# A change to a kernel

A Trainium2 kernel in raw Bass. Each change is traced through the code before it is run; then its result is given, and at the end why.

## The inputs

From the reference program:

~~~python
D_MODEL = 1024
BATCH = 1
SEQ = 256
DEPTH = 1
GDN_HEADS = 8
GDN_DK = 128
GDN_DV = 128
GDN_CONV = 4
GDN_CHUNK = 64
NSA_HEADS = 8
NSA_GROUPS = 2
NSA_DH = 128
CMP_BLOCK = 32
CMP_STRIDE = 16
CMP_HIDDEN = 256
SEL_BLOCK = 64
SEL_TOPN = 16
WINDOW = 512
NSA_Q_BLOCK = 32
FORCE_BONUS = 1000.0
REL_BUCKETS = 32
REL_MAX_DIST = 1024
FFN_HIDDEN = ((8 * D_MODEL + 3 * 256 - 1) // (3 * 256)) * 256
NORM_EPS = 1e-6
GDN_QK_W = GDN_HEADS * GDN_DK
GDN_V_W = GDN_HEADS * GDN_DV
NSA_W = NSA_HEADS * NSA_DH
NSA_KV_W = NSA_GROUPS * NSA_DH
IN_SPLITS = (GDN_QK_W, GDN_QK_W, GDN_V_W, GDN_V_W, GDN_HEADS, GDN_HEADS,
             NSA_W, 6 * NSA_KV_W, 3 * NSA_HEADS, 2 * D_MODEL)
IN_WIDTH = sum(IN_SPLITS)
kernel_name = "hybrid_gdn_nsa_gated_merge_swiglu"
_drawn_inputs = setup_inputs
def setup_inputs(seed: int = 0) -> dict:
    key = jax.random.key(seed)
    ks = jax.random.split(key, 21)
    L = DEPTH
    f32 = jnp.float32
    def nrm(k, shape, scale):
        return jax.random.normal(k, shape, f32) * scale
    dt = jnp.exp(jax.random.uniform(ks[5], (L, GDN_HEADS), f32, math.log(1e-3), math.log(1e-1)))
    return {
        "x": nrm(ks[0], (BATCH, SEQ, D_MODEL), 1.0),
        "norm1_w": 1.0 + nrm(ks[1], (L, D_MODEL), 0.02),
        "w_in": nrm(ks[2], (L, D_MODEL, IN_WIDTH), D_MODEL ** -0.5),
        "conv_w": nrm(ks[3], (L, GDN_CONV, 2 * GDN_QK_W + GDN_V_W), GDN_CONV ** -0.5),
        "a_log": jnp.log(jax.random.uniform(ks[4], (L, GDN_HEADS), f32, 1.0, 16.0)),
        "dt_bias": dt + jnp.log(-jnp.expm1(-dt)),
        "gdn_norm_w": 1.0 + nrm(ks[6], (L, GDN_DV), 0.02),
        "cmp_pe": nrm(ks[7], (L, 2, CMP_BLOCK, NSA_DH), 0.02),
        "cmp_w1": nrm(ks[8], (L, 2, CMP_BLOCK * NSA_DH, CMP_HIDDEN), (CMP_BLOCK * NSA_DH) ** -0.5),
        "cmp_w2": nrm(ks[9], (L, 2, CMP_HIDDEN, NSA_DH), CMP_HIDDEN ** -0.5),
        "q_norm_w": 1.0 + nrm(ks[10], (L, NSA_DH), 0.02),
        "k_norm_w": 1.0 + nrm(ks[11], (L, 3, NSA_DH), 0.02),
        "rel_bias": nrm(ks[12], (REL_BUCKETS, NSA_HEADS), 0.5),
        "w_proj_a": nrm(ks[13], (L, GDN_V_W, D_MODEL), GDN_V_W ** -0.5),
        "w_proj_b": nrm(ks[14], (L, NSA_W, D_MODEL), NSA_W ** -0.5),
        "w_out": nrm(ks[15], (L, D_MODEL, D_MODEL), D_MODEL ** -0.5),
        "norm2_w": 1.0 + nrm(ks[16], (L, D_MODEL), 0.02),
        "w_gate": nrm(ks[17], (L, D_MODEL, FFN_HIDDEN), D_MODEL ** -0.5),
        "w_up": nrm(ks[18], (L, D_MODEL, FFN_HIDDEN), D_MODEL ** -0.5),
        "w_down": nrm(ks[19], (L, FFN_HIDDEN, D_MODEL), FFN_HIDDEN ** -0.5),
    }
def setup_inputs(seed=0):
    import zlib
    import numpy as np
    out = dict(_drawn_inputs(seed))
    spreads = {}
    factors = {'norm1_w': 4.28,
     'gdn_norm_w': 8.0,
     'cmp_pe': 43.521,
     'q_norm_w': 8.0,
     'k_norm_w': 8.0,
     'norm2_w': 13.517,
     'rel_bias': 4.98}
    for name, (base, spread) in spreads.items():
        noise = np.random.default_rng([zlib.crc32(name.encode()), seed]).standard_normal(out[name].shape)
        drawn = base * np.exp(spread * noise) if base else spread * noise
        out[name] = jnp.asarray(drawn.astype(out[name].dtype))
    for name, factor in factors.items():
        out[name] = (out[name] * factor).astype(out[name].dtype)
    return out
~~~

## The kernel

This version passes the check below. Parts that the changes do not touch are left out, as marked.

~~~python
import math
from contextlib import ExitStack
import concourse.bass as bass
import numpy as np
from concourse import mybir
D_MODEL, SEQ = 1024, 256
HEADS, DH = 8, 128
GROUPS = 2
CMP_BLOCK, CMP_STRIDE, CMP_HIDDEN = 32, 16, 256
NCMP = SEQ // CMP_STRIDE - CMP_BLOCK // CMP_STRIDE + 1
CONV = 4
REL_BUCKETS, REL_MAX_DIST = 32, 1024
FFN = ((8 * D_MODEL + 3 * 256 - 1) // (3 * 256)) * 256
EPS = 1e-6
P = 128
TT = SEQ // P
KT = D_MODEL // P
CW = 256
LEVELS = int(math.log2(P))
NEG = -1e30
GQ, GK, GV, GZ = (i * D_MODEL for i in range(4))
GA = 4 * D_MODEL
NQ = GA + 2 * HEADS
NKV = NQ + D_MODEL
KV_W = GROUPS * DH
# ... lines 26 to 47 left out
AT = {k: n for n, k in enumerate(CHUNKS)}
# ... lines 49 to 56 left out
BANK_USE, COPY_NO, BANK_USER = {}, {}, []
# ... lines 58 to 60 left out
    elif _k not in NO_BANK:
# ... lines 62 to 76 left out
SUB = 16
NSUB = P // SUB
FIRST_LEVEL = int(math.log2(SUB))
# ... lines 80 to 83 left out
NB = 4
GRING = 3
# ... lines 86 to 90 left out
def bucket_runs():
    d = np.arange(SEQ)
    exact = REL_BUCKETS // 2
    large = exact + (np.log(np.maximum(d, 1).astype(np.float32) / np.float32(exact)) / np.float32(math.log(REL_MAX_DIST / exact))
                     * np.float32(REL_BUCKETS - exact)).astype(np.int32)
    bucket = np.where(d < exact, d, np.minimum(large, REL_BUCKETS - 1))
    return [(int(r), int(np.flatnonzero(bucket == r)[0]), int((bucket == r).sum())) for r in np.unique(bucket)]
UNITS = [(h, t) for h in range(HEADS) for t in range(TT)]
# ... lines 99 to 113 left out
TAIL = range(AT["gz", 2], AT["pa", 3])
# ... lines 115 to 117 left out
def slot_splits(n):
    if n - 1 in TAIL:
        return []
    if n in EARLY_SPLIT:
# ... lines 122 to 130 stand in the diff
FIRST_HALF_OUT = {(AT["gz", 3], 0)} | {(n, 1) for n in range(len(CHUNKS)) if is_wide(n) and CHUNKS[n][1] % 2 and CHUNKS[n] != ("gz", 3)}
def slot_misc(n, half):
    return [m for m, where in MISC_SLOTS.items() if where == (n, half)]
OUT_PIECES = [(0, slice(0, 512)), (0, slice(512, 1024)), (1, slice(0, 512)), (1, slice(512, 768)), (1, slice(768, 1024))]
# ... lines 135 to 140 left out
def hybrid_block(nc, x, norm1_w, w_in, conv_w, a_log, dt_bias, gdn_norm_w, cmp_pe, cmp_w1, cmp_w2,
                 q_norm_w, k_norm_w, rel_bias, w_proj_a, w_proj_b, w_out, norm2_w, w_gate, w_up, w_down,
                 c_ident, c_upper, c_levels, c_rowvalid, bias_rows, sub_a, sub_d, sub_dt, out):
    f32, f32r, i32, u8 = mybir.dt.float32, mybir.dt.float32r, mybir.dt.int32, mybir.dt.uint8
    ALU, ACT, AX = mybir.AluOpType, mybir.ActivationFunctionType, mybir.AxisListType
    ctx = ExitStack()
    with ctx:
        KB = 1024
        base = 16512
        cursor = [base]
        def at(name, addr, shape, dt=f32):
            return nc.alloc_sbuf_tensor_at(name, shape, dt, offset=addr)
# ... lines 153 to 156 left out
        def own(name, shape, dt=f32):
            n = int(np.prod(shape[1:])) * (1 if dt == u8 else 4)
            return at(name, take(n), shape, dt)
# ... lines 160 to 165 left out
        yb_at = take(16 * KB)
# ... lines 167 to 171 left out
        pcT = at("pcT", yb_at + 9 * KB, [P, 2 * TT, P])
# ... lines 173 to 175 left out
        def ar(i, name, shape=(P, 16, P), dt=f32, off=0):
            return at(name, arena + i * 8 * KB + off, list(shape), dt)
# ... lines 178 to 208 left out
        nqT = own("nqT", [P, HEADS, SEQ])
# ... lines 210 to 212 left out
        sc_at = take(4 * KB)
# ... lines 214 to 216 left out
        pt = [at(f"pt{i}", pt_at + i * 2 * KB, [P, 4, P]) for i in range(2)]
        sc.append(ar(1, "sc2", (P, 2, SEQ)))
        cmp2 = at("cmp2", pt_at + 2 * KB, [P, 2, 2, DH])
        hid = at("hid", pt_at, [P, 2, 2, 32])
        hid_tok = at("hid_tok", pt_at + KB, [P, CW])
        rows_a = at("rows_a", sc_at, [CONV * 24, P])
        rows_b = at("rows_b", sc_at + 512, [NROWS, P])
        wsm = at("wsm", sc_at + KB, [P, KT, NSMALL])
        wsm_hi = at("wsm_hi", pt_at, [P, KT, NSMALL], f32r)
        wsm_lo = at("wsm_lo", pt_at + 1280, [P, KT, NSMALL], f32r)
# ... lines 227 to 239 stand in the diff
        rowvalid = own("rowvalid", [P, 1])
        par = own("par", [P, 2, HEADS])
        col_names = ("g", "gc", "gl", "eg", "beta", "nbeta", "kf", "rk", "rq", "rn", "ss", "of", "t0", "t1", "t2")
        col_all = own("cols", [P, len(col_names), HEADS, TT])
        col = {n: col_all[:, j] for j, n in enumerate(col_names)}
        two = lambda n: col_all[:, col_names.index(n):col_names.index(n) + 2].rearrange("p a h t -> p (a h t)")
        gates = own("gates", [P, TT, 3 * HEADS])
        ksum = own("ksum", [P, 8])
# ... lines 248 to 254 left out
        ps = [ctx.enter_context(nc.psum_tensor(f"ps{i}", [P, 512], f32)) for i in range(8)]
        stream_ps = ps[0:2]
        first_ps = [ps[0][:, 0:SEQ], ps[6][:, 0:SEQ]]
        gdn_ps = ps[2:5]
        log_ps, pt_ps, pv_ps = ps[5], ps[6], ps[7]
        def sem(name):
            return ctx.enter_context(nc.semaphore(name))
# ... lines 262 to 274 left out
        n1_in, bias_far, bias_set = sem("n1_in"), sem("bias_far"), sem("bias_set")
        vec_in, ident_in, const_in, levels_in, small_in, misc_in = sem("vec_in"), sem("ident_in"), sem("const_in"), sem("levels_in"), sem("small_in"), sem("misc_in")
# ... lines 277 to 280 left out
        dve_step, act_step = sem("dve_step"), sem("act_step")
# ... lines 282 to 287 left out
        g_out = [sem(f"g_out{i}") for i in range(GRING)]
        et_ready, kf_ready, ss_ready, on_ready = (sem(n) for n in (
            "et_ready", "kf_ready", "ss_ready", "on_ready"))
        o_scaled = sem("o_scaled")
        sub_out, sub_in, solved, sub_back, diag_in = (sem(n) for n in (
# ... lines 293 to 299 stand in the diff
        key_copied, key_in, key_n = sem("key_copied"), sem("key_in"), sem("key_n")
        flat_done = sem("flat_done")
        m_pe, m_out = sem("m_pe"), sem("m_out")
        hid_raw, hid_mm, hid_th, hid_done, pc_s, pc_e = (sem(n) for n in ("hid_raw", "hid_mm", "hid_th", "hid_done", "pc_s", "pc_e"))
        l_mm, s_done, e_done, p_done, t_mm, t_out, v_mm, v_out = (sem(n) for n in (
            "l_mm", "s_done", "e_done", "p_done", "t_mm", "t_out", "v_mm", "v_out"))
# ... lines 306 to 319 left out
        def wait_bank(eng, n, t=0):
# ... lines 321 to 334 left out
            else:
                eng.wait_ge({"gz": zs_done, "pa": pa_done, "pb": pb_read, "wo": x1_done}[kind], i + part + 1)
        def gu_banks(i):
            first = 2 * (i % 2)
            return (ps[first + 1], ps[first]) if BANK_USE[AT["wo", 3]] % 2 == 0 else (ps[first], ps[first + 1])
        def chunk_source(n):
            kind, i = CHUNKS[n]
            wide = lambda w, c: w.rearrange("(k p) n -> p k n", p=P)[:, :, c:c + CW]
            first = {"gk": GK, "gq": GQ, "gv": GV, "gz": GZ, "nq": NQ, "kc": NKV, "vc": NKV + KV_W, "sv": NKV + 2 * KV_W,
# ... lines 344 to 365 left out
        def wait_use(eng, name, b):
            u = stage_use(name, b)
            eng.wait_ge(g_out[u % GRING], u // GRING + 1)
# ... lines 369 to 388 left out
        def _(sp):
# ... lines 390 to 417 left out
            sp.dma_start(wsm[:, :, 0:2 * HEADS], wi[:, :, GA:GA + 2 * HEADS]).then_inc(small_in, 16)
            sp.dma_start(wsm[:, :, 2 * HEADS:], wi[:, :, NGATE:NGATE + 3 * HEADS]).then_inc(small_in, 16)
            for n in range(4, len(CHUNKS)):
                load_chunk(n)
                if n == AT["gv", 2]:
                    sp.wait_ge(rows_cum, 1)
                    sp.dma_start(bass.AP(sub_a.tensor, 0, [[P, HEADS * TT], [1, P]]), gc_rows[:]).then_inc(rows_stored, 16)
                if n == AT["gv", 3]:
                    sp.wait_ge(rows_stored, 16)
                    sp.dma_start(ET[:], bass.AP(sub_a.tensor, 0, [[0, P], [P, HEADS * TT], [1, P]])).then_inc(rows_in, 16)
# ... lines 428 to 432 left out
        def _(pool):
# ... lines 434 to 447 left out
            pool.dma_start(rel_heads[:], rel_bias).then_inc(misc_in, 16)
            pool.dma_start(rowvalid[:], c_rowvalid).then_inc(misc_in, 16)
            pool.dma_start(par[:, 0, :], a_log[0:1, :].to_broadcast([P, HEADS])).then_inc(misc_in, 16)
            pool.dma_start(par[:, 1, :], dt_bias[0:1, :].to_broadcast([P, HEADS])).then_inc(misc_in, 16)
            for k in range(8):
                pool.wait_ge(conv_done, k + 1)
                if k == 4:
                    pool.wait_ge(csum_mm, 1)
# ... lines 456 to 466 stand in the diff
                nc.gpsimd.tensor_tensor(problems(ET, b), problems(ET, b), upper[:].unsqueeze(1).to_broadcast([P, 4, P]), ALU.mult).then_inc(et_masked, 1)
            pool.wait_ge(flat_zero, 1)
            pool.wait_ge(copied, COPY_NO[AT["kc", 0]] + 1)
            for r in range(2):
                for g in range(GROUPS):
                    dst, src, e = window(0, r, g)
                    nc.gpsimd.tensor_tensor(dst, src, e, ALU.add).then_inc(flat_done, 1)
# ... lines 474 to 483 left out
            rows = lambda t, s: t[s * SUB:(s + 1) * SUB, :, s * SUB:(s + 1) * SUB]
            cells = lambda d, s: bass.AP(d.tensor, s * 16 * SUB * SUB, [[SUB, SUB], [SUB * SUB, 16], [1, SUB]])
            for b in range(NB):
                wait_use(pool, "gram", b)
            for s in range(NSUB):
                pool.dma_start(cells(sub_a, s), rows(ATb, s)).then_inc(sub_out, 16)
# ... lines 490 to 495 stand in the diff
            pool.wait_ge(solved, 1)
            pool.dma_start(sub_d, sub_t[:]).then_inc(sub_back, 16)
            pool.wait_ge(solved, 2)
# ... lines 499 to 501 left out
            for s in range(NSUB):
                pool.dma_start(rows(Db, s), cells(sub_d, s)).then_inc(diag_in, 16)
                pool.dma_start(rows(DTb, s), cells(sub_dt, s)).then_inc(diag_in, 16)
            pool.wait_ge(bias_far, 1)
            pool.wait_ge(bias_set, 1)
            pool.dma_start(bias_rows, bias_v[:].unsqueeze(1).to_broadcast([HEADS, 32, 384])).then_inc(bias_out, 16)
            pool.wait_ge(bias_out, 16)
# ... lines 509 to 516 stand in the diff
                pool.wait_ge(o_scaled, b + 1)
                pool.wait_ge(zs_done, 2 if b < NB // 2 else 4)
                o = problems(kT, b).rearrange("p (h t) c -> p h t c", t=TT)
                z = zs[:].rearrange("p t (h c) -> p h t c", c=P)[:, 2 * b:2 * b + 2]
                nc.gpsimd.tensor_tensor(o, o, z, ALU.mult).then_inc(on_ready, 1)
            for b in range(NB):
                scale_o(b)
        @block.scalar
        def _(act):
            count = [0]
            def link(ins):
                count[0] += 1
                ins.then_inc(act_step, 1)
                act.wait_ge(act_step, count[0])
            act.dma_start(rows_b[ROW_N1:ROW_N1 + KT, :], norm1_w[0].rearrange("(k p) -> k p", p=P)).then_inc(n1_in, 16)
            def split_hi_halves(n):
# ... lines 533 to 535 left out
                nc.scalar.activation(w_hi[n % NSPL][:, 0:KT // 2, :], raw[n][:, 0:KT // 2, :], ACT.Copy).then_inc(early_hi, 1)
                act.wait_ge(raw_in[n], 16)
                nc.scalar.activation(w_hi[n % NSPL][:, KT // 2:, :], raw[n][:, KT // 2:, :], ACT.Copy).then_inc(hi_done, 1)
            def split_hi(n):
# ... lines 540 to 548 left out
                nc.scalar.activation(w_hi[s % NSPL][:], raw[RAW_OF[n]][:], ACT.Copy).then_inc(hi_done, 1)
# ... lines 550 to 558 left out
            nc.scalar.activation(xn_sb[:, 0, 512:], x_sb[:, 0, 512:], ACT.Copy, scale=scol["x"][:, 2:3]).then_inc(xn_late, 1)
            act.wait_ge(pre_pe, 1)
            nc.scalar.activation(cols_b[:, ROW_N1:ROW_N1 + KT], ps[7][:, P + ROW_N1:P + ROW_N1 + KT], ACT.Copy).then_inc(n1_cols, 1)
            act.wait_ge(raw_first, 16)
            nc.scalar.activation(w_hi[0][:, 0:2, :], raw[0][:, 0:2, :], ACT.Copy).then_inc(first_hi, 1)
# ... lines 564 to 597 left out
            def evacuate(n, steps="ab"):
# ... lines 599 to 618 left out
                bank = stream_ps[u % 2][:].rearrange("p (a c) -> p a c", a=2)
                act.wait_ge(half_done, 2 * n + 2)
                if kind in ("gk", "gq", "gv"):
# ... lines 622 to 629 left out
                    for a in range(2):
# ... lines 631 to 633 left out
                        ins = nc.scalar.activation(cacc[k % 2][:, a, :], part, ACT.Copy, scale=tap(k, a, CONV - 1))
# ... lines 635 to 638 left out
            def evacuate_wide(n, t):
                kind, i = CHUNKS[n]
                j = i - 1 + t
                if kind == "nq":
                    act.wait_ge(half_done, 2 * n + 1 + t)
                    bank = stream_ps[(BANK_USE[n] + t) % 2]
# ... lines 645 to 653 left out
                if kind in ("sv", "wv"):
                    act.wait_ge(half_done, 2 * n + 1 + t)
                    bank = stream_ps[(BANK_USE[n] + t) % 2]
                    a, values = (0, vs) if kind == "sv" else (1, vw)
# ... lines 658 to 709 left out
            def row_differences(b):
                act.wait_ge(rows_in, 16)
                act.wait_ge(cols_ready, 2)
                for q in range(4):
                    ins = nc.scalar.activation(problems(ET, b)[:, q, :], problems(ET, b)[:, q, :], ACT.Relu, scale=-1.0, bias=pcol("gc", b)[:, q:q + 1])
                ins.then_inc(rows_diff, 1)
            def gdn(name, blocks):
                for b in blocks:
                    u = stage_use(name, b)
                    bank, done = gdn_ps[u % GRING], g_out[u % GRING]
                    b4 = bank[:].rearrange("p (q c) -> p q c", q=4)
                    if name == "knT" or name[0] in "XT":
# ... lines 722 to 724 left out
                        nc.scalar.activation(problems(dst, b)[:, :, c], b4[:, :, c], ACT.Copy).then_inc(done, 1)
                    elif name == "w0":
                        act.wait_ge(g_mm, u + 1)
                        link(nc.scalar.activation(problems(AXb, b)[:, 0:4:2, :], b4[:, 0:2, :], ACT.Copy))
                        nc.scalar.activation(problems(Db, b)[:, 1:4:2, :], b4[:, 2:4, :], ACT.Copy, scale=-1.0).then_inc(done, 1)
                    elif name == "v1":
                        act.wait_ge(g_mm, u + 1)
                        link(nc.scalar.activation(problems(AXb, b)[:, 1:4:2, :], b4[:, 0:2, :], ACT.Copy))
                        for hh in range(2):
                            h = 2 * b + hh
                            ins = nc.scalar.activation(problems(Db, b)[:, 2 * hh + 1, :], b4[:, 2 + hh, :], ACT.Copy,
# ... lines 736 to 738 left out
                            else:
                                ins.then_inc(done, 1)
                    elif name == "o1":
                        act.wait_ge(done, u // GRING + 1)
                        nc.scalar.activation(problems(kn, b), problems(kT, b), ACT.Square).then_inc(ss_ready, 1)
            def misc(m):
                if m in (TURN_KS, TURN_KW):
                    act.wait_ge(m_pe, m + 1)
                    j = 0 if m == TURN_KS else 1
                    dst = (ksT, kwT)[j][:].rearrange("p g (t c) -> p t g c", t=TT)
                    nc.scalar.activation(dst, log_ps[:].rearrange("p (t g c) -> p t g c", t=TT, g=GROUPS), ACT.Copy,
                                         scale=wk[:, 1 + j:2 + j]).then_inc(m_out, 1)
                elif m == TURN_KC:
                    act.wait_ge(m_pe, m + 1)
                    act.wait_ge(ones_set, 3)
                    nc.scalar.activation(kcT[:, :, 0:NCMP], log_ps[:, 0:32].rearrange("p (g c) -> p g c", g=GROUPS)[:, :, 0:NCMP],
# ... lines 755 to 768 stand in the diff
                elif m == TURN_PC:
                    act.wait_ge(m_pe, m + 1)
                    nc.scalar.activation(pcT[:], log_ps[:].rearrange("p (a c) -> p a c", a=2 * TT), ACT.Copy).then_inc(m_out, 1)
# ... lines 772 to 774 left out
            def unit(i):
                if i < len(UNITS):
# ... lines 777 to 783 left out
                if 2 <= i < len(UNITS) + 2:
# ... lines 785 to 790 left out
                    nc.scalar.activation(pt[j % 2][:, 0:nb, :], pt_ps[:].rearrange("p (a c) -> p a c", a=4)[:, 0:nb, :], ACT.Copy).then_inc(t_out, 1)
                if i >= 3:
# ... lines 793 to 795 left out
                    nc.scalar.activation(nqT[:, h, t * P:(t + 1) * P], pv_ps[:, 0:P], ACT.Copy).then_inc(v_out, 1)
# ... lines 797 to 801 left out
            for n in range(len(CHUNKS) + 1):
# ... lines 803 to 836 left out
                if n in (6, 10):
                    act.wait_ge(csum_mm, 1 if n == 6 else 2)
                    nc.scalar.activation(csum[:], ps[5][:], ACT.Copy).then_inc(csum_out, 1)
                for half in range(2):
# ... lines 841 to 849 left out
                    if n - 1 in (AT["cmpk", 3], AT["cmpv", 3]) and half == 0:
                        act.wait_ge(half_done, 2 * n)
                        nc.scalar.activation(hid_tok[:], ps[6][:, 0:CW], ACT.Copy).then_inc(hid_raw, 1)
# ... lines 853 to 861 left out
                    for b in SPLIT_YA.get((n, half), []):
                        u = stage_use("ot", b)
                        act.wait_ge(g_mm, u + 1)
                        nc.scalar.activation(ya_hi[:, 2 * b:2 * b + 2, :].rearrange("p k c -> p (k c)"), gdn_ps[u % GRING][:], ACT.Copy,
# ... lines 866 to 868 left out
                    for i in slot_units(n, half):
                        unit(i)
                if n == AT["pa", 0]:
# ... lines 872 to 879 stand in the diff
            count = [0]
            def link(ins):
                count[0] += 1
                ins.then_inc(dve_step, 1)
                dve.wait_ge(dve_step, count[0])
            def split_lo_halves(n):
                for k, split, parts, done in ((slice(0, KT // 2), early_hi, n, early_lo), (slice(KT // 2, KT), hi_done, n + 1, lo_done)):
# ... lines 887 to 993 left out
            def conv(k):
                dve.wait_ge(copied, k + 1)
                step = [0, 0]
                for j in range(CONV - 1):
                    for a in range(2):
# ... lines 999 to 1001 left out
                        ins = nc.vector.scalar_tensor_tensor(acc, src[:, a, j:j + SEQ], tap(k, a, j), acc, ALU.mult, ALU.add)
                        if (j, a) == (CONV - 2, 1):
                            ins.then_inc(conv_acc, 1)
                        else:
                            count[0] += 1
                            step[a] = count[0]
                            ins.then_inc(dve_step, 1)
# ... lines 1009 to 1012 left out
            def gdn(name, blocks):
                for b in blocks:
                    u = stage_use(name, b)
                    bank, done = gdn_ps[u % GRING], g_out[u % GRING]
# ... lines 1017 to 1028 left out
                    elif name == "kq":
                        nc.vector.tensor_tensor(problems(ET, b), b4, problems(ET, b), ALU.mult).then_inc(done, 1)
                    elif name[0] in "YZ":
                        l = int(name[1:])
# ... lines 1033 to 1039 stand in the diff
                        nc.vector.tensor_tensor(problems(kT, b)[:, 0:4:2, :], b4[:, 2:4, :],
                                                pcol("rq", b)[:, 0:4:2].unsqueeze(2).to_broadcast([P, 2, P]), ALU.mult).then_inc(done, 1)
                    elif name == "o1":
                        for hh in range(2):
                            q = 2 * hh + 1
                            ins = nc.vector.scalar_tensor_tensor(problems(kT, b)[:, q, :], b4[:, hh, :], pcol("rq", b)[:, q:q + 1],
                                                                 problems(Db, b)[:, q, :], ALU.mult, ALU.add)
                        ins.then_inc(done, 1)
            def output_sums():
                for b in range(NB):
                    dve.wait_ge(ss_ready, b + 1)
                    ins = nc.vector.tensor_reduce(pcol("ss", b), problems(kn, b), AX.X, ALU.add)
# ... lines 1052 to 1056 left out
            def solve_diagonal(part):
# ... lines 1058 to 1069 left out
                for n in (4, 8)[part:part + 1]:
                    firsts = range(0, SUB, 2 * n)
                    low = lambda f: f * down + n * SUB
                    for left in (sub_m, sub_t):
                        for j, f in enumerate(firsts):
# ... lines 1075 to 1077 left out
                            ins = nc.vector.tensor_tensor(view(sub_x, j * n ** 3, (n * n, n), (n, n), (1, n)), view(left, lo, (r, n), (0, n), (c, n)),
                                                          view(sub_t, ro, (0, n), (1, n), (SUB, n)), ALU.mult)
                        link(ins)
                        for j, f in enumerate(firsts):
                            ins = nc.vector.tensor_reduce(view(sub_t, low(f), (SUB, n), (1, n)), view(sub_x, j * n ** 3, (n * n, n), (n, n), (1, n)),
                                                          AX.X, ALU.add)
                        if n == 8 and left is sub_t:
                            ins.then_inc(solved, 1)
# ... lines 1086 to 1090 left out
            def keys(j):
# ... lines 1092 to 1095 left out
                nc.vector.tensor_tensor(key_tok[:, j, :, :], key_tok[:, j, :, :],
                                        scol["c"][:, 4 * j:4 * j + 4].unsqueeze(2).to_broadcast([P, 4, DH]), ALU.mult).then_inc(key_n, 1)
            def flatten():
                dve.wait_ge(copied, COPY_NO[AT["vc", 0]] + 1)
                dve.wait_ge(half_done, 2 * AT["cmpk", 3] + 2)
                for r in range(2):
                    for g in range(GROUPS):
                        dst, src, e = window(1, r, g)
                        nc.vector.tensor_tensor(dst, src, e, ALU.add).then_inc(flat_done, 1)
# ... lines 1105 to 1109 left out
            def misc(m):
                if m == W2_K:
                    dve.wait_ge(m_pe, m + 1)
# ... lines 1113 to 1118 left out
                    nc.vector.tensor_tensor(kc[:], kc[:], scol["d"][0:NCMP, 4:6].unsqueeze(2).to_broadcast([NCMP, GROUPS, DH]), ALU.mult).then_inc(m_out, 1)
                elif m == TURN_LC:
                    dve.wait_ge(m_pe, m + 1)
# ... lines 1122 to 1124 left out
                    valid = pc[:, :, :, 0:NCMP]
                    link(nc.vector.memset(pc[:], NEG))
                    for b in range(2 * TT):
                        a, t = b // TT, b % TT
                        k = NCMP if t else (P - CMP_BLOCK) // CMP_STRIDE + 1
                        first = P * (1 - t) + CMP_BLOCK - 1
                        link(nc.vector.tensor_tensor(pc[:, b, :, 0:k], lg[:, b, :, 0:k], of_head(col["rn"], a, t).unsqueeze(2).to_broadcast([P, 4, k]), ALU.mult))
                        link(nc.vector.tensor_tensor(pc[:, b, :, 0:k], pc[:, b, :, 0:k],
# ... lines 1133 to 1138 stand in the diff
                    link(nc.vector.tensor_reduce(pcs[:], valid, AX.X, ALU.add))
                    link(nc.vector.reciprocal(pcs[:], pcs[:]))
                    by_t = pcs[:].rearrange("p (a t) c -> p t a c", t=TT)
                    link(nc.vector.tensor_scalar(by_t[:, 0], by_t[:, 0], rowvalid[:], None, ALU.mult))
                    g0 = gates[:].rearrange("p t (c a b) -> p t a c b", a=2, b=3)
                    for t in range(TT):
                        ins = nc.vector.tensor_tensor(by_t[:, t], by_t[:, t], g0[:, t, :, :, 0], ALU.mult)
                    link(ins)
                    nc.vector.tensor_tensor(valid, valid, pcs[:].unsqueeze(3).to_broadcast([P, 2 * TT, 4, NCMP]), ALU.mult).then_inc(m_out, 1)
            def unit(i):
# ... lines 1149 to 1159 left out
                if 1 <= i <= len(UNITS):
# ... lines 1161 to 1166 left out
                    nc.vector.tensor_tensor(scol["fac"][:, c2], scol["fac"][:, c2], gates[:, t, 3 * h + 1:3 * h + 3], ALU.mult).then_inc(fac_ready, 1)
                    dve.wait_ge(fac_ready, j + 1)
                    nc.vector.tensor_tensor(sc[j % 3][:, :, 0:w], sc[j % 3][:, :, 0:w], scol["fac"][:, c2].unsqueeze(2).to_broadcast([P, 2, w]),
                                            ALU.mult).then_inc(p_done, 1)
            def evacuate(n, steps="ab"):
                kind, i = CHUNKS[n]
                if kind == "gu" and "a" in steps:
                    dve.wait_ge(gside, i + 1)
                    link(nc.vector.tensor_tensor(gsum[i % 2][:], gsum[i % 2][:], gu_banks(i)[0][:, 0:SEQ], ALU.add))
                    if i == 0:
                        dve.wait_ge(uside, i + 1)
                        nc.vector.tensor_tensor(usum[i % 2][:], usum[i % 2][:], gu_banks(i)[1][:, 0:SEQ], ALU.add).then_inc(usum_done, 1)
                        dve.wait_ge(rows_out, 1)
                    nc.vector.tensor_tensor(gsum[i % 2][:], gsum[i % 2][:], rstd_rows[:], ALU.mult).then_inc(gsum_done, 1)
                    if i > 0:
                        dve.wait_ge(uside, i + 1)
                        nc.vector.tensor_tensor(usum[i % 2][:], usum[i % 2][:], gu_banks(i)[1][:, 0:SEQ], ALU.add).then_inc(usum_done, 1)
# ... lines 1184 to 1196 left out
                bank = stream_ps[u % 2][:].rearrange("p (a c) -> p a c", a=2)
# ... lines 1198 to 1201 left out
            def evacuate_wide(n, t):
                kind, i = CHUNKS[n]
                j = i - 1 + t
                bank = stream_ps[(BANK_USE[n] + t) % 2][:]
# ... lines 1206 to 1237 left out
            for n in range(len(CHUNKS) + 1):
# ... lines 1239 to 1283 left out
                for half in range(2):
# ... lines 1285 to 1316 left out
                        softmax_c()
                    for b in SPLIT_YA.get((n, half), []):
                        dve.wait_ge(ya_hi_done, b + 1)
# ... lines 1320 to 1327 stand in the diff
                        split_lo(n + 2)
                    if (n, half) == (AT["gz", 3], 1):
                        output_sums()
# ... lines 1331 to 1336 stand in the diff
            for i, (t, c) in enumerate(OUT_PIECES):
                if i < 3:
                    dve.wait_ge(dn_last, i + 1)
                else:
                    dve.wait_ge(half_done, 2 * len(CHUNKS))
                bank = ps[4 + 2 * t + c.start // 512][:, c.start % 512:(c.stop - 1) % 512 + 1]
                nc.vector.scalar_tensor_tensor(out_sb[:, t, c], bank, scol["x"][:, 4 + t:5 + t], x1[:, t, c], ALU.mult, ALU.add).then_inc(fin, 1)
        @block.tensor
        def _(pe):
# ... lines 1346 to 1396 left out
            def half_chunk(n, half):
# ... lines 1398 to 1468 left out
                elif is_wide(n):
                    w4 = [w[:].rearrange("p k c -> p (k c)").rearrange("p (k c) -> p k c", k=KT // 2) for w in (hi, lo)]
                    bank = stream_ps[(BANK_USE[n] + half) % 2][:]
# ... lines 1472 to 1480 left out
                else:
                    bank = stream_ps[BANK_USE[n] % 2][:, half * SEQ:(half + 1) * SEQ]
# ... lines 1483 to 1545 left out
            def gdn(name, blocks):
                for b in blocks:
# ... lines 1548 to 1590 left out
                    elif name == "w0":
                        wait_use(pe, f"Z{LEVELS - 1}", b)
# ... lines 1593 to 1617 left out
            def turn_q(p):
# ... lines 1619 to 1622 left out
                for c in range(2):
                    if p == 1:
                        pe.wait_ge(nq_out, c + 1)
                    for q in range(4):
                        h, t = 2 * c + q // 2, q % 2
                        last = transpose(gdn_ps[c][:, q * P:(q + 1) * P], nq_tok[p][:, t, h * P:(h + 1) * P])
                    last.then_inc(nq_turned, 1)
            def turn_o(b):
                u = stage_use("ot", b)
                if b == GRING:
                    pe.wait_ge(ya_lo_done, 1)
# ... lines 1634 to 1639 stand in the diff
            def misc(m):
                if m >= 1:
                    pe.wait_ge(m_out, m)
                if m in (TURN_KS, TURN_KW):
                    j = 0 if m == TURN_KS else 1
# ... lines 1645 to 1647 left out
                elif m == W2_K:
                    pe.wait_ge(hid_done, 1)
                    pe.wait_ge(cmp2_in, 16)
                    for g in range(GROUPS):
                        for a in range(2):
                            last = pe.matmul(log_ps[0:NCMP, g * DH:(g + 1) * DH], hid[:, 0, a, g * 16:g * 16 + NCMP], cmp2[:, 0, a, :],
                                             start=(a == 0), stop=(a == 1))
                elif m == W2_V:
                    pe.wait_ge(hid_done, 2)
                    for a in range(2):
                        for c in range(4):
# ... lines 1659 to 1664 stand in the diff
                elif m == LOGITS_C:
                    pe.wait_ge(nq_out, 4)
                    for c in range(4):
                        last = pe.matmul(log_ps[32 * c:32 * c + 32, :], kcT[:, c // 2, :], nqT[:, 2 * c:2 * c + 2, :].rearrange("p h c -> p (h c)"),
                                         start=True, stop=True)
                elif m in (TURN_LC, TURN_PC):
                    for b in range(2 * TT):
                        src = sc[0][:].rearrange("p a c -> p (a c)")[:, b * P:(b + 1) * P] if m == TURN_LC else pc[:, b].rearrange("p c n -> p (c n)")
                        last = transpose(log_ps[:, b * P:(b + 1) * P], src)
                last.then_inc(m_pe, 1)
            def unit(i):
                if i < len(UNITS):
# ... lines 1677 to 1680 left out
                    else:
                        pe.wait_ge(m_out, TURN_KW + 1)
# ... lines 1683 to 1696 left out
                if i >= 3:
                    j = i - 3
                    h, t = UNITS[j]
                    g = h // 4
                    pe.wait_ge(t_out, j + 1)
# ... lines 1702 to 1713 stand in the diff
                for half in range(2):
                    last = half_chunk(n, half)
                    if last is not None:
# ... lines 1717 to 1755 left out
                    for b in TURN_O.get((n, half), []):
                        turn_o(b)
def shape_constants():
# ... lines 1759 to 1770 stand in the diff
       "rel_bias", "w_proj_a", "w_proj_b", "w_out", "norm2_w", "w_gate", "w_up", "w_down"]
def kernel(**inputs):
    import concourse.bacc as bacc
    from concourse.bass_utils import run_bass_kernel_spmd
    nc = bacc.Bacc("TRN2", target_bir_lowering=False, num_devices=1)
    arrays = {n: np.ascontiguousarray(inputs[n]) for n in INS}
    arrays["rel_bias"] = np.ascontiguousarray(arrays["rel_bias"].T)
# ... lines 1778 to 1785 left out
~~~

## The check

Each version is built for the chip and then run in the instruction-level simulator with its race detector on. The run must end, and the outputs must be finite and agree with the reference within bounds. A version can fail by a data race, a semaphore race, a deadlock, NaN or inf, wrong values, a read of memory that it has not written, or a refusal by the build. The simulator fills memory that was never written with NaN and refuses most reads of bytes that still belong to an earlier tile.

## Change 1, to the kernel above

~~~diff
--- before.py
+++ after.py
@@ -122,9 +122,9 @@
         return [EARLY_SPLIT[n]]
     return [] if n + 1 in EARLY_SPLIT.values() else [n + 1]
 SOLVES = {(AT["nq", 1], 1): 0, (AT["nq", 2], 0): 1}
-W2_K, TURN_KC, TURN_KS, LOGITS_C, TURN_LC, TURN_PC, TURN_KW, W2_V = range(8)
+W2_K, TURN_KC, TURN_KS, LOGITS_C, TURN_LC, TURN_PC, TURN_KW, W2_V, ALL_OC = range(9)
 MISC_SLOTS = {W2_K: (AT["sv", 1], 0), TURN_KC: (AT["wv", 0], 0), TURN_KS: (AT["wv", 0], 1), LOGITS_C: (AT["cmpv", 1], 1),
-              TURN_KW: (AT["gz", 1], 0), TURN_LC: (AT["wv", 1], 1), TURN_PC: (AT["gz", 0], 1), W2_V: (AT["gz", 3], 0)}
+              TURN_KW: (AT["gz", 1], 0), TURN_LC: (AT["wv", 1], 1), TURN_PC: (AT["gz", 0], 1), W2_V: (AT["gz", 2], 0), ALL_OC: (AT["gz", 2], 1)}
 SOFTMAX_C = (AT["cmpv", 2], 0)
 TURN_O = {(AT["mga", 2], 1): [0], (AT["mga", 3], 0): [1], (AT["mga", 3], 1): [2], (AT["pa", 0], 0): [3]}
 SPLIT_YA = {(AT["mga", 3], 0): [0], (AT["mga", 3], 1): [1], (AT["pa", 0], 0): [2], (AT["pa", 0], 1): [3]}
@@ -227,13 +227,14 @@
         gate_t = own("gate_t", [P, 2, SEQ])
         gates_t = [gate_t, ar(2, "gate_u", (P, 2, SEQ), off=4 * KB)]
         ident, upper, gc_rows = own("ident", [P, P]), own("upper", [P, P]), own("gc_rows", [HEADS * TT, P])
-        vcz = at("vcz", yb_at + 12 * KB, [P, 4, DH])
+        vcv = at("vcv", yb_at + 12 * KB, [P, DH])
+        oc = ar(4, "oc", (P, 4, 2 * SEQ))
         ones = own("ones", [P, 4])
         small_ch = ar(3, "small_ch", (NSMALL, SEQ))
         ones_sq = ar(8, "ones_sq", (P, P))
         cols_a = ar(8, "cols_a", (P, CONV * 24), off=512)
-        levels = own("levels", [P, 2 * LEVELS, P], u8)
-        rel_heads = at("rel_heads", sc_at + 2560, [HEADS, REL_BUCKETS])
+        levels = own("levels", [P, LEVELS - FIRST_LEVEL, P], u8)
+        rel_heads = own("rel_heads", [HEADS, REL_BUCKETS])
         bias_v = at("bias_v", z_at, [HEADS, 384])
         cols_b = own("cols_b", [P, NROWS])
         small = own("small", [P, TT, NSMALL])
@@ -293,7 +294,7 @@
             "sub_out", "sub_in", "solved", "sub_back", "diag_in"))
         small_raw, small_mm = sem("small_raw"), sem("small_mm")
         stage_cols, flat_zero = sem("stage_cols"), sem("flat_zero")
-        fac_ready, vc_zero = sem("fac_ready"), sem("vc_zero")
+        fac_ready, oc_added, oc_out = sem("fac_ready"), sem("oc_added"), sem("oc_out")
         cmp2_in, et_scaled = sem("cmp2_in"), sem("et_scaled")
         of_ready, zt, zs_done = sem("of_ready"), sem("zt"), sem("zs_done")
         nq_sq, nq_turned, nq_out = sem("nq_sq"), sem("nq_turned"), sem("nq_out")
@@ -456,11 +457,6 @@
                 src = (kT if k < 4 else qT)[:, 4 * (k % 4):4 * (k % 4) + 4, :]
                 nc.gpsimd.tensor_tensor(csq[k % 4][:].rearrange("p a (t c) -> p (a t) c", t=TT), src, src, ALU.mult).then_inc(conv_sq, 1)
             pool.dma_start(levels[:], c_levels).then_inc(levels_in, 16)
-            pool.wait_ge(misc_in, 64)
-            nc.gpsimd.memset(bias_v[:, SEQ:], NEG).then_inc(bias_far, 1)
-            for r, first, count in bucket_runs():
-                ins = nc.gpsimd.tensor_copy(bias_v[:, SEQ - first - count:SEQ - first], rel_heads[:, r:r + 1].to_broadcast([HEADS, count]))
-            ins.then_inc(bias_set, 1)
             pool.wait_ge(conv_acc, 12)
             for b in range(NB):
                 pool.wait_ge(et_ready, b + 1)
@@ -490,6 +486,11 @@
             pool.wait_ge(sub_out, 16 * NSUB)
             pool.dma_start(sub_m[:], sub_a).then_inc(sub_in, 16)
             pool.dma_start(cmp2[:], cmp_w2[0].rearrange("c (k p) d -> p c k d", p=P)).then_inc(cmp2_in, 16)
+            pool.wait_ge(misc_in, 64)
+            nc.gpsimd.memset(bias_v[:, SEQ:], NEG).then_inc(bias_far, 1)
+            for r, first, count in bucket_runs():
+                ins = nc.gpsimd.tensor_copy(bias_v[:, SEQ - first - count:SEQ - first], rel_heads[:, r:r + 1].to_broadcast([HEADS, count]))
+            ins.then_inc(bias_set, 1)
             pool.wait_ge(hi_done, SPLIT_NO[AHEAD[-1]] + 1)
             wait_lo(pool, SPLIT_NO[AHEAD[-1]])
             nc.gpsimd.memset(Db[:], 0.0).then_inc(d_init, 1)
@@ -509,8 +510,6 @@
             for a in range(4):
                 pool.dma_start(bias_g[32 * a:32 * a + 32, :, :],
                                bass.AP(bias_rows.tensor, P - 1 - 32 * a, [[383, 32], [384 * 32, HEADS], [1, SEQ]])).then_inc(bias_in, 16)
-            pool.wait_ge(m_out, TURN_KW + 1)
-            nc.gpsimd.memset(vcz[:], 0.0).then_inc(vc_zero, 1)
             def scale_o(b):
                 pool.wait_ge(of_ready, 1)
                 nc.gpsimd.tensor_tensor(problems(kT, b), problems(kT, b), wide_col("of", b), ALU.mult).then_inc(o_scaled, 1)
@@ -755,14 +754,18 @@
                                          ACT.Copy, scale=wk[:, 0:1]).then_inc(m_out, 1)
                 elif m == W2_V:
                     act.wait_ge(m_pe, m + 1)
-                    act.wait_ge(vc_zero, 1)
                     for c in range(4):
                         rows = slice(32 * c, 32 * c + NCMP)
-                        ins = nc.scalar.activation(vcz[rows, c, :], pv_ps[rows, DH:2 * DH], ACT.Copy)
+                        ins = nc.scalar.activation(vcv[rows, :], pv_ps[rows, DH:2 * DH], ACT.Copy)
                         if c < 3:
                             link(ins)
                         else:
                             ins.then_inc(m_out, 1)
+                elif m == ALL_OC:
+                    act.wait_ge(m_pe, m + 1)
+                    for c in (0, 1):
+                        ins = nc.scalar.activation(oc[:, c, :], (pv_ps, *gdn_ps)[c][:], ACT.Copy)
+                    ins.then_inc(oc_out, 1)
                 elif m == LOGITS_C:
                     act.wait_ge(m_pe, m + 1)
                     nc.scalar.activation(sc[0][:].rearrange("p a c -> p (a c)"), log_ps[:], ACT.Copy).then_inc(m_out, 1)
@@ -872,8 +875,8 @@
                     act.wait_ge(g_mm, NB * len(STAGES))
                     act.dma_start(x1[:], x[0].rearrange("(t p) d -> p t d", p=P)).then_inc(xres_in, 16)
                 if n == AT["mgb", 0]:
-                    act.wait_ge(v_out, len(UNITS))
                     for b in range(NB):
+                        act.wait_ge(oc_added, b + 1)
                         nc.scalar.activation(yb_hi[:, 2 * b:2 * b + 2, :], nqT[:, 2 * b:2 * b + 2, :], ACT.Copy).then_inc(yb_hi_done, 1)
         @block.vector
         def _(dve):
@@ -1033,7 +1036,7 @@
                         if l == FIRST_LEVEL and b == 0:
                             dve.wait_ge(levels_in, 16)
                         c = level_columns(name)
-                        m = levels[:, l + (LEVELS if name[0] == "Z" else 0), c].unsqueeze(1).to_broadcast([P, 4, c.stop - c.start])
+                        m = levels[:, l - FIRST_LEVEL, c].unsqueeze(1).to_broadcast([P, 4, c.stop - c.start])
                         nc.vector.copy_predicated(problems(Db if name[0] == "Y" else DTb, b)[:, :, c], m, b4[:, :, c]).then_inc(done, 1)
                     elif name == "s1":
                         link(nc.vector.tensor_copy(problems(Db, b)[:, 0:4:2, :], b4[:, 0:2, :]))
@@ -1133,6 +1136,16 @@
                                                      bias_g[:, a:HEADS:2, first:first + CMP_STRIDE * (k - 1) + 1:CMP_STRIDE], ALU.add))
                     link(nc.vector.tensor_reduce(pcm[:], valid, AX.X, ALU.max))
                     nc.vector.tensor_tensor(valid, valid, pcm[:].unsqueeze(3).to_broadcast([P, 2 * TT, 4, NCMP]), ALU.subtract).then_inc(pc_s, 1)
+            def copy_oc():
+                dve.wait_ge(m_pe, ALL_OC + 1)
+                for c in (2, 3):
+                    ins = nc.vector.tensor_copy(oc[:, c, :], gdn_ps[c - 1][:])
+                ins.then_inc(oc_out, 1)
+            def add_oc(b):
+                dve.wait_ge(oc_out, 2)
+                dve.wait_ge(v_out, 4 * b + 4)
+                o = nqT[:, 2 * b:2 * b + 2, :].rearrange("p h c -> p (h c)")
+                nc.vector.tensor_tensor(o, o, oc[:, b, :], ALU.add).then_inc(oc_added, 1)
             def softmax_c():
                     valid = pc[:, :, :, 0:NCMP]
                     dve.wait_ge(pc_e, 1)
@@ -1320,8 +1333,12 @@
                         nc.vector.scalar_tensor_tensor(ya_lo[:, 2 * b:2 * b + 2, :].rearrange("p k c -> p (k c)"), gdn_ps[stage_use("ot", b) % GRING][:], zw[:],
                                                        ya_hi[:, 2 * b:2 * b + 2, :].rearrange("p k c -> p (k c)").bitcast(f32),
                                                        ALU.mult, ALU.subtract).then_inc(ya_lo_done, 1)
+                    if (n, half) == (AT["gz", 2], 1):
+                        copy_oc()
                     for i in slot_units(n, half):
                         unit(i)
+                        if i in (8, 12, 16):
+                            add_oc(i // 4 - 2)
                     if (n, half) == (AT["mga", 0], 0):
                         split_lo(n + 1)
                     if half == 1 and n in TAIL and n != AT["gz", 3]:
@@ -1331,6 +1348,7 @@
                     if (n, half) == (AT["mga", 1], 0):
                         output_factor()
                 if n == AT["mgb", 0]:
+                    add_oc(NB - 1)
                     for b in range(NB):
                         dve.wait_ge(yb_hi_done, b + 1)
                         nc.vector.tensor_tensor(yb_lo[:, 2 * b:2 * b + 2, :], nqT[:, 2 * b:2 * b + 2, :], yb_hi[:, 2 * b:2 * b + 2, :].bitcast(f32), ALU.subtract).then_inc(yb_lo_done, 1)
@@ -1634,6 +1652,8 @@
                 else:
                     pe.wait_ge(g_out[u % GRING], u // GRING)
                 pe.wait_ge(on_ready, b + 1)
+                if b == 0:
+                    pe.wait_ge(oc_out, 2)
                 for q in range(4):
                     last = transpose(gdn_ps[u % GRING][:, q * P:(q + 1) * P], problems(kT, b)[:, q, :])
                 last.then_inc(g_mm, 1)
@@ -1659,6 +1679,12 @@
                             g = c // 2
                             last = pe.matmul(pv_ps[32 * c:32 * c + 16, DH:2 * DH], hid[:, 1, a, g * 16:(g + 1) * 16], cmp2[:, 1, a, :],
                                              start=(a == 0), stop=(a == 1))
+                elif m == ALL_OC:
+                    for b in range(NB - GRING, NB):
+                        wait_use(pe, "o1", b)
+                    for c, bank in enumerate((pv_ps, *gdn_ps)):
+                        rows = slice(32 * c, 32 * c + NCMP)
+                        last = pe.matmul(bank[:], vcv[rows, :], pcT[rows, :, :].rearrange("p b c -> p (b c)"), start=True, stop=True)
                 elif m == TURN_KC:
                     for g in range(GROUPS):
                         last = transpose(log_ps[:, g * 16:g * 16 + NCMP], kc[:, g, :], NCMP)
@@ -1702,12 +1728,11 @@
                     if j >= 1:
                         pe.wait_ge(v_out, j)
                     else:
-                        pe.wait_ge(m_out, W2_V + 1)
+                        pe.wait_ge(oc_out, 2)
                     o = pv_ps[:, 0:P]
-                    pe.matmul(o, vcz[:, h // 2, :], pcT[:, (h % 2) * TT + t, :], start=True, stop=False)
                     for a, values in enumerate((vs, vw)):
                         for k in range(t + 1):
-                            last = pe.matmul(o, values[:, k, g, :], pt[j % 2][:, a * (t + 1) + k, :], start=False, stop=(a == 1 and k == t))
+                            last = pe.matmul(o, values[:, k, g, :], pt[j % 2][:, a * (t + 1) + k, :], start=(a == 0 and k == 0), stop=(a == 1 and k == t))
                     last.then_inc(v_mm, 1)
             for n in range(len(CHUNKS)):
                 kind, _ = CHUNKS[n]
@@ -1759,12 +1784,11 @@
     i = np.arange(P)
     ident = np.eye(P, dtype=np.float32)
     upper = (i[:, None] <= i[None, :]).astype(np.float32)
-    levels = np.zeros((P, 2 * LEVELS, P), np.float32)
-    for l in range(LEVELS):
+    levels = np.zeros((P, LEVELS - FIRST_LEVEL, P), np.float32)
+    for l in range(FIRST_LEVEL, LEVELS):
         s = 1 << l
         m = (i[:, None] // (2 * s) == i[None, :] // (2 * s)) & (i[:, None] // s % 2 == 1) & (i[None, :] // s % 2 == 0)
-        levels[:, l, :] = m
-        levels[:, LEVELS + l, :] = m.T
+        levels[:, l - FIRST_LEVEL, :] = m.T if l == LEVELS - 1 else m
     rowvalid = (i >= CMP_BLOCK - 1).astype(np.float32)[:, None]
     return {"c_ident": ident, "c_upper": upper, "c_levels": levels, "c_rowvalid": rowvalid}
 INS = ["x", "norm1_w", "w_in", "conv_w", "a_log", "dt_bias", "gdn_norm_w", "cmp_pe", "cmp_w1", "cmp_w2", "q_norm_w", "k_norm_w",
~~~

### Trace

1. Hunks in order.
- Misc numbering: adds `ALL_OC` = 8, moves `W2_V` from (gz 3, 0) to (gz 2, 0), and puts `ALL_OC` at (gz 2, 1).
- Buffers: `vcz` [P,4,128] becomes `vcv` [P,128] at `yb_at + 12 KB`. `oc`, 8 KB, is new in arena slot 4. `levels` goes from 14 to 3 planes of u8. `rel_heads` gets its own bytes.
- Semaphores: `vc_zero` goes; `oc_added` and `oc_out` come.
- Pool: the `bias_v` fill moves behind the `sub_m` and `cmp2` DMAs. The `vcz` memset goes.
- Scalar: `W2_V` copies into `vcv`; `ALL_OC` copies ps7 and ps2 to `oc`; the `yb_hi` loop waits `oc_added`.
- Vector: mask index `l - FIRST_LEVEL`; `copy_oc`, `add_oc` and their calls.
- Tensor: `turn_o(0)` waits `oc_out`; `ALL_OC` has four matmuls; `unit` loses its compressed matmul.
- Host: three level planes, the last transposed.

2. Levels. `LEVELS` = 7, `SUB` = 16, so `FIRST_LEVEL` = 4 and the planes are 0, 1, 2 for l = 4, 5, 6. The DMA still copies whole to whole. Do both Y and Z exist at one level? The plane for l = 6 is `m.T`, those for 4 and 5 are `m`. The stage list is left out. The printed `wait_use(pe, f"Z{LEVELS - 1}", b)` shows that Z6 exists. The scalar branch `name[0] in "XT"` copies other stages by columns, which fits Z only at the last level. No printed line names Z4, Z5 or Y6. This stays unproved, with nothing against it.

3. Space. `levels` shrinks from 14*128 = 1792 to 3*128 = 384 bytes; `rel_heads` adds 32*4 = 128. The net is a saving. `vcv` ends at 12.5 KB of the 16 KB at `yb_at`, and `pcT` holds 9 to 11 KB, so they are disjoint.

4. The moved bias fill. `rel_heads` is now read after the gram stages. In its old place, `sc_at + 2560`, other tenants of the `sc_at` region could have overwritten it; its new bytes are its own, filled under `misc_in` 64. `bias_v` at `z_at` is written later. Its consumer DMA still waits `bias_far` 1 and `bias_set` 1, further down the same Pool program. Another tenant of `z_at` at that time cannot be seen in the left-out allocation lines.

5. `vcv`. The old memset waited `m_out` >= `TURN_KW + 1` = 7. Is that order lost? PE `misc(7)` does `pe.wait_ge(m_out, m)` with m = 7, and scalar then waits `m_pe` 8, so the copy is still behind the seventh `m_out`. It writes rows 32c to 32c+14 from `pv_ps` columns 128 to 255, and W2_V's matmuls wrote rows 32c to 32c+15. The unwritten rows between are never read: `ALL_OC` takes `slice(32 * c, 32 * c + NCMP)`, with NCMP = 16 - 2 + 1 = 15. Nothing needs the zeros now.

6. Does W2_V run too early at gz 2? PE waits `hid_done` 2. `SOFTMAX_C` is at cmpv 2 and `TURN_PC`, m = 5, at gz 0; the hidden-value chain starts one chunk after cmpv 3. `cmp2` and `hid` share bytes with `pt`; moving the reader earlier relaxes that.

7. `ALL_OC` matmuls. `pe.wait_ge(m_out, 8)` includes W2_V's copy and, through order, `TURN_PC`'s `pcT`. Operands: `vcv[rows, :]` is [15, 128], `pcT[rows]` is [15, 512], the output is [128, 512] fp32 = 2 KiB, exactly one bank. Are start partitions 0, 32, 64, 96 legal? The Trainium skill's tiling section allows row positions 0/32/64/96. The PSUM page also warns that different row tiles must not write one bank at once; here each c has its own bank, ps7, ps2, ps3, ps4, so no collision arises.

8. Values. `pcT` partition 32c + n holds head pair c, and its free index is (a, t, p), because `pc[:, b]` is transposed with b = a*TT + t. The old unit used `pcT[:, (h % 2) * TT + t, :]` and `vcz[:, h // 2]`. So `oc[:, c]` has columns (h%2, t, p), which equals `nqT[:, 2c:2c+2, :]` flattened: 2*256 = 512. W2_V used g = c//2 for pair c, which equals h//4. The sum agrees.

9. Are ps2 to ps4 free? `wait_use(pe, "o1", b)` for b = 1, 2, 3 covers the last use of all three ring banks. Vector evacuates o1 with `done`; scalar's Square under o1 reads SBUF only. Could o1 be issued by PE after (gz 2, 1), leaving PE waiting on itself? The stage slots are left out. `output_sums` at (gz 3, 1) on Vector needs every o1, which puts them at or before there, not certainly before (gz 2, 1). This is the main open question about a hang.

10. Bank hand-on. Scalar reads ps7 and ps2, Vector ps3 and ps4, both after `m_pe` 9. Each group increments `oc_out` once, on its last instruction; every waiter uses 2, the full total, so no partial count satisfies anyone. PE `unit` for j = 0 waits `oc_out` 2 before writing ps7 again, and `turn_o(0)` waits it before ps2 to ps4. Later ring uses follow on PE; `gu_banks` comes later still.

11. Unit accumulation. The first matmul is now a = 0, k = 0 with `start=True`; the last is a = 1, k = t with `stop=True`. For t = 0 that is two matmuls, the first starting and the second adding. Correct.

12. `add_oc`. The calls: i = 8 gives b 0 and `v_out` 4; i = 12 gives b 1 and 8; i = 16 gives b 2 and 12. Scalar makes `v_out` 4 in unit 6, 8 in unit 10, 12 in unit 14, each two units earlier, needing Vector only up to those units. No cycle. `UNITS` has two per head, so heads 2b and 2b+1 are units 4b to 4b+3, all evacuated at `v_out` 4b+4. b = 3 waits 16 at mgb 0, where scalar formerly waited the same total. Scalar then takes `oc_added` 1 to 4 in order; Vector's `yb_lo` reads `nqT` after `yb_hi_done`, so behind the add.

13. Could the first units block scalar before `ALL_OC`? Unit 3 on PE needs `oc_out` 2, so scalar and Vector must reach their copies before unit 3's v evacuation. Vector prints `copy_oc()` directly before `slot_units`. Scalar's misc loop lies in left-out lines; only its `slot_units` loop is printed, coming after left-out lines in the half. Nothing printed reverses the order.

14. `oc` in arena slot 4, live from gz 2 to mgb 0. Is another tenant live? `sc2` is in slot 1, `gate_u` in slot 2, `small_ch` in 3, `ones_sq` and `cols_a` in 8. The owner of slot 4 is left out. PE waits o1, so GDN operands such as `Db` are already consumed. A clash with `kn`, read by `output_sums` at gz 3, or with `x1`, loaded at pa 0, would be a fault; the printed lines do not place either in slot 4.

15. Weighing. The riskiest access is `ALL_OC` writing ps2 to ps4. It is closed against older data by `wait_use(pe, "o1", b)` and against newer by `pe.wait_ge(oc_out, 2)`. Residual doubts are the tenant of slot 4, the o1 slot and the Z stage list. None has a printed line against it, so the forecast is a pass.

Verdict before the run: it passes the check (chance of passing: 73 in 100).

### Result

The version passed the check. It also gave the right result on a Trainium2 chip.

## Why change 1 passed

A near version failed with a data race:

~~~text
RaceCondition: Single-core race (core 0)
WRITE(sub_x_129) without proper synchronization with prior op READ(rel_heads_153) which is Pool instruction #58, but this WRITE is only synchronized with Pool instructions through #41.
Prior Instruction I-560 :  PL TensorCopy out=[dt.float32@bias_v_154_set+255:[[384, 8], [1, 1]]] in=[dt.float32@rel_heads_153_set:[[32, 8], [1, 1]]] 
Current Instruction I-2052 : DVE TensorTensor out=[dt.float32@sub_x_129_set:[[512, 128], [1, 512]]] in=[dt.float32@sub_m_118_set+8:[[256, 128], [1, 8], [0, 8], [16, 8]], dt.float32@sub_t_119_set:[[256, 128], [0, 8], [1, 8], [16, 8]]] op=AluOpType.mult  update:S[dve_step]++1
~~~

From that version to this one:

~~~diff
--- before.py
+++ after.py
@@ -234,6 +234,6 @@
         ones_sq = ar(8, "ones_sq", (P, P))
         cols_a = ar(8, "cols_a", (P, CONV * 24), off=512)
-        levels = own("levels", [P, 2 * LEVELS, P], u8)
-        rel_heads = at("rel_heads", sc_at + 2560, [HEADS, REL_BUCKETS])
+        levels = own("levels", [P, LEVELS - FIRST_LEVEL, P], u8)
+        rel_heads = own("rel_heads", [HEADS, REL_BUCKETS])
         bias_v = at("bias_v", z_at, [HEADS, 384])
         cols_b = own("cols_b", [P, NROWS])
@@ -1037,5 +1037,5 @@
                             dve.wait_ge(levels_in, 16)
                         c = level_columns(name)
-                        m = levels[:, l + (LEVELS if name[0] == "Z" else 0), c].unsqueeze(1).to_broadcast([P, 4, c.stop - c.start])
+                        m = levels[:, l - FIRST_LEVEL, c].unsqueeze(1).to_broadcast([P, 4, c.stop - c.start])
                         nc.vector.copy_predicated(problems(Db if name[0] == "Y" else DTb, b)[:, :, c], m, b4[:, :, c]).then_inc(done, 1)
                     elif name == "s1":
@@ -1338,6 +1338,6 @@
                     for i in slot_units(n, half):
                         unit(i)
-                        if i in (9, 17, 25):
-                            add_oc((i - 9) // 8)
+                        if i in (8, 12, 16):
+                            add_oc(i // 4 - 2)
                     if (n, half) == (AT["mga", 0], 0):
                         split_lo(n + 1)
@@ -1785,10 +1785,9 @@
     ident = np.eye(P, dtype=np.float32)
     upper = (i[:, None] <= i[None, :]).astype(np.float32)
-    levels = np.zeros((P, 2 * LEVELS, P), np.float32)
-    for l in range(LEVELS):
+    levels = np.zeros((P, LEVELS - FIRST_LEVEL, P), np.float32)
+    for l in range(FIRST_LEVEL, LEVELS):
         s = 1 << l
         m = (i[:, None] // (2 * s) == i[None, :] // (2 * s)) & (i[:, None] // s % 2 == 1) & (i[None, :] // s % 2 == 0)
-        levels[:, l, :] = m
-        levels[:, LEVELS + l, :] = m.T
+        levels[:, l - FIRST_LEVEL, :] = m.T if l == LEVELS - 1 else m
     rowvalid = (i >= CMP_BLOCK - 1).astype(np.float32)[:, None]
     return {"c_ident": ident, "c_upper": upper, "c_levels": levels, "c_rowvalid": rowvalid}
~~~

The delicate spot is the bias fill, which now runs on Pool after the `sub_m` DMA that starts the diagonal solve. `tensor_copy(bias_v[...], rel_heads[...])` can therefore still be reading while Vector solves.

The near version has the late fill with `rel_heads = at("rel_heads", sc_at + 2560, ...)`. Its message pairs Pool's read of `rel_heads_153` (Pool instruction #58) with Vector's write of `sub_x_129`, synchronized with Pool only through #41. That is a write after an unordered read: the two names share bytes.

`rel_heads = own("rel_heads", [HEADS, REL_BUCKETS])` removes the sharing, so the pair needs no order. The smaller `levels` more than pays for it: 1792 bytes fall to 384, and `rel_heads` takes 128.

In the earlier passing kernel the fill stood in Pool's program before the masks and the `sub_in` DMA; Vector's waits, in left-out lines, likely ordered it there.

A second fault was likely behind the race (not run). The near version called `add_oc` at `i in (9, 17, 25)`. With 16 units, `j = i - 3` ends at i = 18, so 25 never comes. `oc_added` would reach 3 while scalar waits for 4. Here `(8, 12, 16)` reaches all three.

The rule, from the message: overlapping accesses on two engines, at least one of them a write, need an ordering wait.

The trace in hindsight. The forecast was right. Step 4 decided it: `rel_heads` is read later, its old place had other tenants, and "its new bytes are its own". It did not name `sub_x`, whose address is left out. Step 15 ranked `ALL_OC` on ps2 to ps4 as riskiest; the near run shows `rel_heads` was at least as delicate. Step 12 counts the `add_oc` calls correctly: `v_out` 4, 8 and 12 come in units 6, 10 and 14. 

The pass settles, for this schedule, the doubts resting on left-out lines: the Z stage list (step 2), the tenant of `z_at` (step 4), the slot of o1 (step 9), scalar's order (step 13) and the tenant of arena slot 4 (step 14).

To carry over. When a reader is moved later on its engine, check every other name laid over the same bytes and whether the next writer still waits for that reader; otherwise the pair needs an ordering wait, or the data bytes of its own, as `rel_heads` has here.
